# A change to a kernel

A Trainium2 kernel in raw Bass. Each change is traced through the code before it is run; then its result is given, and at the end why.

## The inputs

From the reference program:

~~~python
D_MODEL = 1024
BATCH = 1
SEQ = 512
DEPTH = 1
DEC_BATCH = 1
DEC_SEQ = 1024
PAST_LEN = 128
MIX_DIM = D_MODEL
POOL_WINDOWS = (2, 4, 8, 16)
N_POOL_GROUPS = len(POOL_WINDOWS)
POOL_DIM = MIX_DIM // 2
POOL_GROUP_DIM = POOL_DIM // N_POOL_GROUPS
N_HEADS = 8
QK_NOPE_DIM = 64
QK_ROPE_DIM = 32
V_HEAD_DIM = 64
ATTN_DIM = N_HEADS * V_HEAD_DIM
Q_LORA_RANK = 384
KV_LORA_RANK = 256
ROPE_THETA = 10000.0
Q_BLOCK = 128
IN_PROJ_DIM = POOL_DIM + Q_LORA_RANK + KV_LORA_RANK + QK_ROPE_DIM
N_EXPERTS = 16
CAPACITY_FACTOR = 2
FFN_HIDDEN = 512
LN_EPS = 1e-5
RMS_EPS = 1e-6
DEEPNORM_ALPHA = (2.0 * DEPTH) ** 0.25
DEEPNORM_BETA = (8.0 * DEPTH) ** -0.25
kernel_name = "hybrid_pool_mla_expert_choice_encoder"
_drawn_inputs = setup_inputs
def setup_inputs(seed: int = 0) -> dict:
    key = jax.random.key(seed)
    ks = jax.random.split(key, 24)
    f32 = jnp.float32
    L = DEPTH
    def nrm(k, shape, scale):
        return jax.random.normal(k, shape, f32) * scale
    return {
        "x_prompt": jax.random.normal(ks[0], (BATCH, SEQ, D_MODEL), f32),
        "x_sample": jax.random.normal(ks[1], (DEC_BATCH, DEC_SEQ, D_MODEL), f32),
        "ln_in_g": 1.0 + nrm(ks[2], (D_MODEL,), 0.02),
        "ln_in_b": nrm(ks[3], (D_MODEL,), 0.02),
        "w_in": nrm(ks[4], (L, D_MODEL, IN_PROJ_DIM), D_MODEL ** -0.5),
        "w_pool": nrm(ks[5], (L, N_POOL_GROUPS, POOL_GROUP_DIM, POOL_GROUP_DIM), POOL_GROUP_DIM ** -0.5),
        "pool_scale": 1.0 + nrm(ks[6], (L, POOL_DIM), 0.1),
        "q_norm_g": 1.0 + nrm(ks[7], (L, Q_LORA_RANK), 0.02),
        "w_uq": nrm(ks[8], (L, Q_LORA_RANK, N_HEADS * (QK_NOPE_DIM + QK_ROPE_DIM)), Q_LORA_RANK ** -0.5),
        "kv_norm_g": 1.0 + nrm(ks[9], (L, KV_LORA_RANK), 0.02),
        "w_ukv": nrm(ks[10], (L, KV_LORA_RANK, N_HEADS * (QK_NOPE_DIM + V_HEAD_DIM)), KV_LORA_RANK ** -0.5),
        "w_o": nrm(ks[11], (L, MIX_DIM, D_MODEL), MIX_DIM ** -0.5 * DEEPNORM_BETA),
        "ln1_g": 1.0 + nrm(ks[12], (L, D_MODEL), 0.02),
        "ln1_b": nrm(ks[13], (L, D_MODEL), 0.02),
        "w_router": nrm(ks[14], (L, D_MODEL, N_EXPERTS), D_MODEL ** -0.5),
        "w_gate": nrm(ks[15], (L, N_EXPERTS, D_MODEL, FFN_HIDDEN), D_MODEL ** -0.5),
        "w_up": nrm(ks[16], (L, N_EXPERTS, D_MODEL, FFN_HIDDEN), D_MODEL ** -0.5),
        "w_down": nrm(ks[17], (L, N_EXPERTS, FFN_HIDDEN, D_MODEL), FFN_HIDDEN ** -0.5 * DEEPNORM_BETA),
        "ln2_g": 1.0 + nrm(ks[18], (L, D_MODEL), 0.02),
        "ln2_b": nrm(ks[19], (L, D_MODEL), 0.02),
    }
def setup_inputs(seed=0):
    import zlib
    import numpy as np
    out = dict(_drawn_inputs(seed))
    spreads = {}
    factors = {'ln_in_b': 2.879,
     'q_norm_g': 8.0,
     'kv_norm_g': 8.0,
     'ln2_g': 24.351,
     'ln2_b': 23.88,
     'pool_scale': 4.472,
     'ln1_g': 2.677,
     'ln1_b': 3.73}
    for name, (base, spread) in spreads.items():
        noise = np.random.default_rng([zlib.crc32(name.encode()), seed]).standard_normal(out[name].shape)
        drawn = base * np.exp(spread * noise) if base else spread * noise
        out[name] = __import__('jax').numpy.asarray(drawn.astype(out[name].dtype))
    for name, factor in factors.items():
        out[name] = (out[name] * factor).astype(out[name].dtype)
    return out
~~~

## The kernel

This version passes the check below. Parts that the changes do not touch are left out, as marked.

~~~python
from contextlib import ExitStack
import concourse.bass as bass
from concourse import mybir
import numpy as np
F32, F32R, U32, I32 = mybir.dt.float32, mybir.dt.float32r, mybir.dt.uint32, mybir.dt.int32
ALU, ACT, AX = mybir.AluOpType, mybir.ActivationFunctionType, mybir.AxisListType
P = 128
D = 1024
S_SAMPLE, S_PROMPT = 1024, 512
T = S_SAMPLE + S_PROMPT
N_TILES = T // P
SAMPLE_TILES = S_SAMPLE // P
# ... lines 13 to 15 left out
QK = NOPE + ROPE
Q_RANK, KV_RANK = 384, 256
IN_DIM = POOL_DIM + Q_RANK + KV_RANK + ROPE
N_EXPERTS, FFN = 16, 512
# ... lines 20 to 23 left out
KD = D // P
# ... lines 25 to 38 left out
    for n, after in zip(numbers, numbers[1:] + [None]):
# ... lines 40 to 50 left out
def phase_project(nc, ident, dram, late, handed):
    with ExitStack() as ctx:
# ... lines 53 to 86 left out
        consts_loaded, ln_loaded = m.sem("a_consts_loaded"), m.sem("a_ln_loaded")
# ... lines 88 to 114 left out
        def _(sp):
# ... lines 116 to 144 left out
            def rows_of(t):
                name, t = ("x_sample", t) if t < SAMPLE_TILES else ("x_prompt", t - SAMPLE_TILES)
                return dram[name][t * P:(t + 1) * P, :]
# ... lines 148 to 240 left out
        def _(act):
# ... lines 242 to 256 left out
            def square(j, s):
                act.wait_ge(lat_done, 2 * (2 * j + s) + 1)
                act.wait_ge(sq_done, 2 * (2 * j + s))
                act.activation(squares[:, :], ps_lat[0][:, 0:Q_RANK], ACT.Square, scale=Q_RANK ** -0.5,
                               accum_out=mean_sq[:, s, 0:1]).then_inc(sq_done, 1)
                act.wait_ge(lat_done, 2 * (2 * j + s) + 2)
                act.wait_ge(sq_done, 2 * (2 * j + s) + 1)
                act.activation(squares[:, 0:KV_RANK], ps_lat[1][:, 0:KV_RANK], ACT.Square, scale=KV_RANK ** -0.5,
                               accum_out=mean_sq[:, s, 1:2]).then_inc(sq_done, 1)
# ... lines 266 to 270 left out
            def copy_latT(j, s):
# ... lines 272 to 278 left out
                act.activation(qT_hi[:, :, cols], qT[:, :, cols], ACT.Copy).then_inc(q_hi_done, 1)
            def copy_v(j, s, bank):
                act.wait_ge(v_done, 2 * j + s + 1)
                act.wait_ge(v_stored[s], 16 * j)
                act.activation(v_out[:, s, :, 0, :], bank[:, :].rearrange("p (h v) -> p h v", v=V_DIM), ACT.Copy).then_inc(v_hi_done, 1)
# ... lines 284 to 305 left out
            act.activation(handed.key_weights(w_hi), handed.wk_as_rows(), ACT.Copy).then_inc(handed.w_hi_done, 1)
            act.wait_ge(handed.wq_widened, 4)
            act.activation(handed.query_weights(w_hi), handed.wq_as_rows(), ACT.Copy).then_inc(handed.w_hi_done, 1)
# ... lines 309 to 315 left out
        def _(dve):
# ... lines 317 to 403 left out
            dve.wait_ge(ln_loaded, 16)
# ... lines 405 to 564 left out
def phase_attention(nc, ident, dram, late, handed):
    with ExitStack() as ctx:
# ... lines 567 to 598 left out
        neg_max = m.sb("neg_max", [P, 2, 2])
# ... lines 600 to 639 left out
        def _(sp):
            v_rows = dram["v"].rearrange("(t p) c -> p t c", p=P)
            def load_v(column, head):
                sp.dma_start(f32(v_parts[:, :, head, :, :].rearrange("p t a v -> p t (a v)")),
                             v_rows[:, :, bass.ds(column, 2 * V_DIM)]).then_inc(v_loaded[head], 16)
# ... lines 645 to 647 left out
            def load_rotary(head, cols, loaded):
                for part, to in (("hi", k_hi), ("lo", k_lo)):
                    sp.dma_start(f32(to[0:2 * ROPE, head, cols]), dram["krT_" + part][:, cols]).then_inc(loaded, 16)
# ... lines 651 to 673 left out
            def step(i, last=False):
                if last:
                    load_output_weights()
                if not last:
                    at = [sp.snap((i + 1) * 2 * size) for size in (QK, 1)]
# ... lines 679 to 742 left out
        def _(act):
            def round_key_weights(i):
                act.wait_ge(wk_loaded, 32 * (i + 1))
                act.wait_ge(k_done, 3 * i)
                act.activation(handed.key_weights(latent_hi), handed.wk_as_rows(), ACT.Copy).then_inc(w_hi_done, 1)
            def round_query_weights(i):
                act.wait_ge(wq_widened, 4 * (i + 1))
                act.wait_ge(q_done, BLOCKS * i)
                act.activation(handed.query_weights(latent_hi), handed.wq_as_rows(), ACT.Copy).then_inc(w_hi_done, 1)
            def round_q(i, b):
# ... lines 753 to 755 left out
                act.activation(q_hi[:, b % 2, :], q_work[:, :], ACT.Copy).then_inc(q_hi_done, 1)
            def round_probsT(i, n):
                unit = unit_of[n]
                for h in range(2):
                    act.wait_ge(o_done, UNITS * i + max(unit - 1, 0))
                    act.wait_ge(t_done, HALVES * i + 2 * n + h + 1)
                    act.activation(pT_hi[unit % 2][half_place(n, h)], ps_t[h][:, :].rearrange("p (k t) -> p k t", t=P),
                                   ACT.Copy).then_inc(t_hi_done, 1)
# ... lines 764 to 772 left out
            def copy_low(i, unit):
                act.wait_ge(o_done, UNITS * i + unit + 1)
                act.wait_ge(o_added, UNITS * i + max(unit - 1, 0))
                act.activation(o_low[:, unit % 2, :], ps_unit[unit][V_DIM:P, :], ACT.Copy).then_inc(o_low_copied, 1)
            def copy_inverses(i):
                act.wait_ge(inv_turned, i + 1)
                act.wait_ge(inv_stored, 16 * i)
                act.activation(inv_row[:, :], ps_q[inv_as_rows], ACT.Copy).then_inc(inv_copied, 1)
            def round_keys(i, blocks=range(3)):
                for blk in blocks:
                    act.wait_ge(k_done, 3 * i + blk + 1)
                    for head in range(2):
                        act.activation(k_hi[NOPE:P, head, blk * BLK:(blk + 1) * BLK],
                                       ps_k[blk][head * NOPE:(head + 1) * NOPE, :], ACT.Copy).then_inc(k_hi_done, 1)
# ... lines 787 to 819 left out
        def _(dve):
# ... lines 821 to 849 left out
            def rest_probsT(i, n):
# ... lines 851 to 855 left out
                for h in range(2):
                    dve.wait_ge(t_hi_done, HALVES * i + 2 * n + h + 1)
                    at = half_place(n, h)
                    nc.vector.tensor_tensor(pT_lo[unit % 2][at], ps_t[h][:, :].rearrange("p (k t) -> p k t", t=P),
                                            f32(pT_hi[unit % 2][at]), ALU.subtract).then_inc(t_lo_done, 1)
# ... lines 861 to 919 left out
        def _(pe):
# ... lines 921 to 990 left out
            def step(i, last=False):
# ... lines 992 to 1010 left out
                nc.tensor.transpose(ps_q[inv_as_rows], inv_sum[:, :, :].rearrange("p h t -> p (h t)"), ident[:, :]).then_inc(inv_turned, 1)
# ... lines 1012 to 1032 left out
class AttentionStart:
# ... lines 1034 to 1041 left out
    POOL_COLS, LATENT_COLS, REST_COLS = slice(0, 512), slice(512, 1024), slice(1024, 1024 + P)
    def queries(self, w, blk):
        return w[:, 3:6, self.POOL_COLS] if blk == 2 else w[:, 0:3, self.POOL_COLS if blk else self.LATENT_COLS]
    def keys(self, part, blk):
        if blk == 0:
            return self.first_keys[:, part * 1024:(part + 1) * 1024].rearrange("p (k t) -> p k t", k=KVT_)
        w = (self.w_hi, self.w_lo)[part]
# ... lines 1049 to 1063 left out
    def load_keys(self, sp, dram, blk):
        cols = slice(blk * 512, (blk + 1) * 512)
        for x, part in enumerate(("hi", "lo")):
            sp.dma_start(f32(self.keys(x, blk)), dram["kvT_" + part].rearrange("(k p) t -> p k t", p=P)[:, :, cols]).then_inc(self.kv_loaded[blk], 16)
    def load_queries(self, sp, dram, blk):
        cols = slice(blk * 512, (blk + 1) * 512)
        for part, w in (("hi", self.w_hi), ("lo", self.w_lo)):
            sp.dma_start(f32(self.queries(w, blk)), dram["qT_" + part].rearrange("(k p) t -> p k t", p=P)[:, :, cols]).then_inc(self.q_loaded[blk], 16)
    def load_weights(self, nc, sp, dram, q_column, head):
        w_q = dram["w_uq"].rearrange("(t p) (h c) -> p t (h c)", p=P, c=QK)
        w_k = dram["w_ukv"].rearrange("(t p) (h c) -> t p h c", p=P, c=NOPE + V_DIM)
        sp.dma_start(self.wq_raw[:, :, :, :].rearrange("p t h c -> p t (h c)"),
                     w_q[:, :, bass.ds(q_column, 2 * QK)]).then_inc(self.wq_loaded, 16)
        for k in range(KVT_):
            sp.dma_start(self.wk_raw[:, k, :, :], w_k[k][:, bass.ds(head, 2), 0:NOPE]).then_inc(self.wk_loaded, 16)
class ExpertWeights:
    CHUNK, HALF, N_CHUNKS = 2048, FFN // 2, 6
# ... lines 1081 to 1086 left out
        self.rows = [self.raw[t // 2][:, t % 2 * D:(t % 2 + 1) * D] for t in range(N_TILES)]
# ... lines 1088 to 1091 left out
    def load(self, sp, e, c):
        if c in self.DOWN:
            rows = slice((c - 4) * 2 * P, (c - 3) * 2 * P)
            src = self.dram["w_down"][bass.ds(e, 1), rows, :].rearrange("e (k p) d -> p (e k) d", p=P)
            dst = self.raw[c].rearrange("p (k d) -> p k d", d=D)
        else:
            w = self.dram["w_gate" if c in self.GATE else "w_up"]
            cols = slice(c // 2 * self.HALF, (c // 2 + 1) * self.HALF)
            src = w[bass.ds(e, 1), :, cols].rearrange("e (k p) f -> p (e k) f", p=P)
            dst = self.raw[c].rearrange("p (k f) -> p k f", f=self.HALF)
        sp.dma_start(dst, src).then_inc(self.loaded[c], 16)
def phase_mix(nc, ident, dram, route, experts, late, first_rows):
    with ExitStack() as ctx:
# ... lines 1105 to 1117 left out
        x1T = m.sb("x1T", [P, KD, P])
        GROUPS, STRIP = 4, 32
        w_router, add_groups = m.sb("w_router", [P, KD, STRIP]), m.sb("add_groups", [P, N_EXPERTS])
        logitsT, neg_max, e_logits = m.sb("logitsT", [P, P]), m.sb("router_neg_max", [P, 1]), m.sb("e_logits", [P, N_EXPERTS])
        e_sum, e_inv = m.sb("e_sum", [P, 1]), m.sb("e_inv", [P, 1])
        quarter = lambda x: slice(32 * x, 32 * x + N_EXPERTS)
        SAMPLE_LISTS, PROMPT_LISTS, ALL_LISTS = slice(0, 32 + N_EXPERTS), slice(64, 96 + N_EXPERTS), slice(0, 96 + N_EXPERTS)
        HALF_SAMPLE, HALF_PROMPT = S_SAMPLE // 2, S_PROMPT // 2
        affinity = m.sb("affinity", [P, ALL_LISTS.stop])
        affT = m.sb("affT_sample", [SAMPLE_LISTS.stop, HALF_SAMPLE])
        left = [m.sb(f"topk_left{s}", [ALL_LISTS.stop, HALF_SAMPLE]) for s in range(2)]
        value, index = m.sb("topk_value", [P, CAP_SAMPLE + CAP_PROMPT]), m.sb("topk_index", [P, CAP_SAMPLE + CAP_PROMPT], U32)
        lists = m.sb("topk_lists", [P, 2, P])
        turned_second = m.sb("topk_turned_second", [P, 2, 2, N_EXPERTS])
        first_wins, token_f = m.sb("topk_first_wins", [P, 2, N_EXPERTS]), m.sb("topk_token_f", [P, 2, N_EXPERTS])
        ps_mix = [m.ps(f"ps_mix{s}", (P, D)) for s in range(2)]
        ps_t = [m.ps(f"ps_x1T{s}") for s in range(2)]
        ps_r, ps_a = m.ps("ps_router"), m.ps("ps_affinity")
        consts_loaded, ln_loaded, filled = late.consts_loaded, m.sem("c_ln_loaded"), m.sem("c_filled")
# ... lines 1137 to 1146 left out
        wo_done, summed, stats_part, stats_done = m.sem("c_wo_done"), m.sem("c_summed"), m.sem("c_stats_part"), m.sem("c_stats_done")
        eps_added, rstd_done, centred, scaled, x1_done = (m.sem("c_" + x) for x in ("eps_added", "rstd_done", "centred", "scaled", "x1_done"))
        acc_done, groups_step = m.sem("c_acc_done"), m.sem("c_groups_step")
        x1_stored, acc_stored = [m.sem(f"c_x1_stored{s}") for s in range(2)], [m.sem(f"c_acc_stored{s}") for s in range(2)]
        t_done, t_copied, logits_done, logits_copied, logits_turned = (m.sem("c_" + x) for x in ("t_done", "t_copied", "logits_done", "logits_copied", "logits_turned"))
        r_max_done, r_exp_done, r_inv_done, r_aff_done, aff_turned, aff_copied = (
            m.sem("c_" + x) for x in ("r_max_done", "r_exp_done", "r_inv_done", "r_aff_done", "aff_turned", "aff_copied"))
        topk_step, lists_turned, lists_copied = m.sem("c_topk_step"), m.sem("c_lists_turned"), m.sem("c_lists_copied")
        values_listed = m.sem("c_values_listed")
# ... lines 1156 to 1162 stand in the diff
        def found_in(source, part):
            rows = quarter(part)
            got = source[rows, 0:CAP_SAMPLE] if part < 2 else source[rows, PROMPT_FIRST:PROMPT_FIRST + CAP_PROMPT]
            if part % 2:
                got = got[:, ::-1]
            return got if part < 2 else got.unsqueeze(1).to_broadcast([N_EXPERTS, 2, CAP_PROMPT])
        def list_row(x, part):
            to = lists[quarter(part), x, :]
            return to if part < 2 else to.rearrange("p (a c) -> p a c", a=2)
        block = ctx.enter_context(nc.Block())
        def steps(eng, step):
            for s in range(2):
                step(s)
            with eng.Fori(1, SAMPLE_TILES // 4 + 1) as i:
                for b in range(2):
                    step(2 * i + b, b)
            for s in range(SAMPLE_TILES // 2 + 2, N_TILES + 2):
                step(s)
        def has(s, lag):
            return not isinstance(s, int) or lag <= s < N_TILES + lag
        def rows_of(t):
            if not isinstance(t, int) or t < SAMPLE_TILES // 2:
                return quarter(0)
            return quarter(1 if t < SAMPLE_TILES else 2 if t < SAMPLE_TILES + 2 else 3)
        @block.sync
        def _(sp):
            def load_d(s, slot):
                sp.dma_start(d[slot], dram["dT"].rearrange("(k p) t -> p k t", p=P)[:, :, bass.ds(s * P, P)]).then_inc(d_loaded[slot], 16)
            def load_mix(s, slot):
                cols = bass.ds(s * P, P)
# ... lines 1193 to 1200 left out
            def load_x0(s, slot):
                sp.dma_start(x0[:, slot, :], dram["x0"][bass.ds(s * P, P), :]).then_inc(x0_loaded[slot], 16)
# ... lines 1203 to 1208 left out
            sp.dma_start(ln_g[:, :], dram["ln1_g"].partition_broadcast(P)).then_inc(ln_loaded, 16)
            sp.dma_start(ln_b[:, :], dram["ln1_b"].partition_broadcast(P)).then_inc(ln_loaded, 16)
            sp.wait_ge(filled, 7)
            sp.dma_start(w_router[:, :, 0:N_EXPERTS], dram["w_router"].rearrange("(k p) e -> p k e", p=P)).then_inc(ln_loaded, 16)
            load_x0(1, 1)
            def step(s, slot=None):
                slot = s % 2 if slot is None else slot
                if not isinstance(s, int) or s + 2 < N_TILES:
                    sp.wait_ge(mix_lo_done, s + 1)
                    sp.wait_ge(pool_done, s + 1)
                    if isinstance(s, int) and s + 2 == SAMPLE_TILES:
# ... lines 1220 to 1231 left out
                if has(s, 1):
                    t = s - 1
                    sp.wait_ge(x1_done, s)
                    sp.dma_start(dram["x1"][bass.ds(t * P, P), :], x1[:, 1 - slot, :]).then_inc(x1_stored[1 - slot], 16)
                    sp.wait_ge(acc_done, s)
                    sp.dma_start(dram["acc"][bass.ds(t * P, P), :], acc[:, 1 - slot, :]).then_inc(acc_stored[1 - slot], 16)
# ... lines 1238 to 1242 left out
        def _(pool):
# ... lines 1244 to 1246 left out
            pool.memset(affinity[:, :], 0.0).then_inc(filled, 1)
            pool.memset(left[(JOIN - 1) % 2][:, :], -1.0).then_inc(filled, 1)
            pool.memset(affT[:, :], -1.0).then_inc(filled, 1)
            pool.memset(lists[:, :, :], 0.0).then_inc(filled, 1)
            pool.memset(w_router[:, :, :], 0.0).then_inc(filled, 1)
            pool.wait_ge(filled, 7)
            strips = ident[:, :].rearrange("p (g c) -> p c g", g=GROUPS)[:, 0:N_EXPERTS, :]
            pool.tensor_tensor(add_groups[:, :], strips[:, :, 0], strips[:, :, 1], ALU.add).then_inc(groups_step, 1)
            for g in range(2, GROUPS):
                pool.wait_ge(groups_step, g - 1)
                pool.tensor_tensor(add_groups[:, :], add_groups[:, :], strips[:, :, g], ALU.add).then_inc(groups_step, 1)
            pool.wait_ge(ln_loaded, 48)
            def step(s, slot=None):
                slot = s % 2 if slot is None else slot
                if not has(s, 0):
# ... lines 1262 to 1276 left out
            for q, (rows, source) in enumerate(zip(first_rows.into, first_rows.sources(dram))):
                pool.wait_ge(lists_copied, q + 2)
                pool.indirect_dma_start(rows, None, source,
                                        bass.IndirectOffsetOnAxis(ap=route["rows"][q][:, 0:1], axis=0)).then_inc(first_rows.gathered[q], 16)
        @block.scalar
        def _(act):
            def round_attention(s, slot):
                act.wait_ge(mix_scaled, s + 1)
                if not isinstance(s, int) or s >= 2:
                    act.wait_ge(wo_done, s - 1)
                act.activation(mix_hi[:, slot, 4:8, :], mix_raw[:, slot, :, :], ACT.Copy).then_inc(mix_hi_done, 1)
            def round_pool(s, slot):
                act.wait_ge(pool_done, s + 1)
                act.activation(mix_hi[:, slot, 0:4, :], ps_t[0][:, :].rearrange("p (k t) -> p k t", t=P), ACT.Copy).then_inc(pool_hi_done, 1)
            for k in range(KD):
                act.wait_ge(w_loaded[k], 16)
                act.activation(w_hi[k], w_raw[k], ACT.Copy).then_inc(w_hi_done, 1)
                if k == 0:
                    round_pool(0, 0)
                elif k == 3:
                    round_attention(0, 0)
            def split_expert(c):
                act.wait_ge(wo_done, N_TILES)
                act.wait_ge(experts.loaded[c], 16)
# ... lines 1301 to 1313 stand in the diff
                if has(s, -1) and not (isinstance(s, int) and s + 1 >= N_TILES):
                    round_attention(s + 1, 1 - slot)
                    round_pool(s + 1, 1 - slot)
                if has(s, 1):
                    if not isinstance(s, int) or s >= 3:
# ... lines 1319 to 1328 stand in the diff
                            act.wait_ge(logits_done, s - 1)
# ... lines 1330 to 1335 stand in the diff
            act.wait_ge(topk_step, TOPK_STEPS - 4 - 1)
            for part in range(4):
                act.activation(list_row(1, part), found_in(value, part), ACT.Copy).then_inc(values_listed, 1)
        @block.vector
        def _(dve):
            def scale_attention(s, slot):
# ... lines 1342 to 1344 left out
            def rest_attention(s, slot):
                dve.wait_ge(mix_hi_done, s + 1)
                nc.vector.tensor_tensor(mix_lo[:, slot, 4:8, :], mix_raw[:, slot, :, :], f32(mix_hi[:, slot, 4:8, :]),
                                        ALU.subtract).then_inc(mix_lo_done, 1)
            def rest_pool(s, slot):
                dve.wait_ge(pool_hi_done, s + 1)
                nc.vector.tensor_tensor(mix_lo[:, slot, 0:4, :], ps_t[0][:, :].rearrange("p (k t) -> p k t", t=P),
                                        f32(mix_hi[:, slot, 0:4, :]), ALU.subtract).then_inc(pool_lo_done, 1)
            nc.vector.tensor_reduce(second_half[:, :], ident[:, CAP_PROMPT:2 * CAP_PROMPT], op=ALU.add, axis=AX.X).then_inc(half_known, 1)
            dve.wait_ge(consts_loaded, 32)
            nc.vector.tensor_tensor(w_pool, w_pool, pool_scale, ALU.mult).then_inc(wp_scaled, 1)
            for k in range(KD):
                dve.wait_ge(w_hi_done, k + 1)
                nc.vector.tensor_tensor(w_lo[k], w_raw[k], f32(w_hi[k]), ALU.subtract).then_inc(w_lo_done, 1)
                if k == 0:
                    rest_pool(0, 0)
                elif k == 3:
                    scale_attention(0, 0)
                    rest_attention(0, 0)
            scale_attention(1, 1)
            dve.wait_ge(ln_loaded, 48)
            dve.wait_ge(filled, 7)
            now, buffer, n_steps = affT, 0, 0
            def topk_round(r, rows, size, first=False, replace=(None, None)):
# ... lines 1369 to 1374 left out
                after = left[buffer]
                replaced, width = replace
                if replaced is not None:
                    nc.vector.match_replace(after[replaced, 0:width], value[replaced, 8 * r:8 * r + 8],
                                            now[replaced, 0:width], -1.0).then_inc(topk_step, 1)
                    n_steps += 1
                nc.vector.max_index(index[rows, 8 * r:8 * r + 8], eight, now[rows, 0:size]).then_inc(topk_step, 1)
                now, buffer = after, 1 - buffer
                n_steps += 2
# ... lines 1384 to 1400 stand in the diff
                    nc.vector.tensor_reduce(neg_max[:, :], ps_a[:, 0:N_EXPERTS], op=ALU.max, axis=AX.X, negate=True).then_inc(r_max_done, 1)
                if has(s, 2):
                    dve.wait_ge(r_exp_done, s - 1)
                    nc.vector.reciprocal(e_inv[:, :], e_sum[:, :]).then_inc(r_inv_done, 1)
# ... lines 1405 to 1410 stand in the diff
                        dve.wait_ge(acc_done, s - 1)
                        dve.wait_ge(x1_stored[slot], 16 * (s // 2) if isinstance(s, int) else 8 * (s - slot))
                    dve.wait_ge(x0_loaded[slot], 16 * (s // 2 + 1) if isinstance(s, int) else 8 * (s - slot) + 16)
                    dve.wait_ge(wo_done, s + 1)
                    nc.vector.scalar_tensor_tensor(out=x1[:, slot, :], in0=x0[:, slot, :], scalar=ALPHA, in1=ps_mix[slot][:, :],
                                                   op0=ALU.mult, op1=ALU.add).then_inc(summed, 1)
# ... lines 1417 to 1425 left out
                    dve.wait_ge(stats_done, s + 1)
                    nc.vector.scalar_tensor_tensor(out=x1[:, slot, :], in0=x1[:, slot, :], scalar=moments[:, slot, 0:1], in1=ln_g[:, :],
                                                   op0=ALU.subtract, op1=ALU.mult).then_inc(centred, 1)
                    if isinstance(s, int) and s == N_TILES - 1:
                        dve.wait_ge(x1_done, s)
                        dve.wait_ge(rstd_done, s + 1)
# ... lines 1432 to 1449 stand in the diff
            steps(dve, step)
            assert next(sample_rounds, None) is None
            dve.wait_ge(aff_copied, N_TILES)
            for r in range(JOIN, ROUNDS - 1):
                topk_round(r, ALL_LISTS, HALF_SAMPLE, replace=(ALL_LISTS, HALF_SAMPLE))
            topk_round(ROUNDS - 1, ALL_LISTS, HALF_SAMPLE, replace=(PROMPT_LISTS, HALF_PROMPT))
            for r in range(ROUNDS, JOIN + PROMPT_ROUNDS):
                topk_round(r, PROMPT_LISTS, HALF_PROMPT,
                           replace=(None, None) if r == JOIN + PROMPT_ROUNDS - 1 else (PROMPT_LISTS, HALF_PROMPT))
            n = n_steps
            dve.wait_ge(topk_step, n)
            for part, first_token in enumerate((0, HALF_SAMPLE, S_SAMPLE, S_SAMPLE + HALF_PROMPT)):
                to, got = list_row(0, part), found_in(index, part)
                if part == 0:
                    nc.vector.tensor_copy(to, got).then_inc(topk_step, 1)
                else:
                    nc.vector.tensor_scalar(to, got, float(first_token), None, ALU.add).then_inc(topk_step, 1)
            assert n + 4 == TOPK_STEPS
            dve.wait_ge(lists_turned, 1)
            by_list = lambda x: ps_r[:, x * P:(x + 1) * P].rearrange("p (q c) -> p q c", q=2)
            first, second = (lambda x: by_list(x)[:, :, 0:N_EXPERTS]), (lambda x: by_list(x)[:, :, 32:32 + N_EXPERTS])
            nc.vector.tensor_copy(turned_second[:, :, :, :], ps_r[:, 0:2 * P].rearrange("p (x q c) -> p x q c", x=2, q=2)[:, :, :, 32:32 + N_EXPERTS]).then_inc(merge_step, 1)
# ... lines 1472 to 1482 left out
            nc.vector.tensor_scalar(route["rows"][1], token_f[:, 1, :], 2.0, second_half[:, 0:1], ALU.mult, ALU.add).then_inc(lists_copied, 1)
        @block.tensor
        def _(pe):
# ... lines 1486 to 1490 left out
            def output_slices(s, slot, order):
                for n in order:
                    first = isinstance(s, int) and s == 0
                    k = (FIRST_ORDER if first else K_ORDER)[n]
                    if first:
                        pe.wait_ge(w_lo_done, n + 1)
                    for h in range(2):
                        cols = slice(h * 512, (h + 1) * 512)
                        last = three_passes(nc, ps_mix[slot][:, cols], mix_hi[:, slot, k, :], mix_lo[:, slot, k, :],
                                            w_hi[k][:, cols], w_lo[k][:, cols], n == 0, n == KD - 1)
                return last
            def step(s, slot=None):
                slot = s % 2 if slot is None else slot
                if has(s, 0):
# ... lines 1505 to 1508 left out
                    else:
                        pe.wait_ge(mix_lo_done, s + 1)
                    if not isinstance(s, int) or s >= 2:
                        pe.wait_ge(summed, s - 1)
                    output_slices(s, slot, range(0, 3))
# ... lines 1514 to 1543 stand in the diff
                        if not isinstance(s, int) or s >= 2:
                            pe.wait_ge(t_copied, 2 * (s - 1))
                        if h == 0 and not (isinstance(s, int) and s + 1 >= N_TILES):
                            pe.wait_ge(pool_lo_done, s + 2)
                        for k in range(4):
# ... lines 1549 to 1558 stand in the diff
            for x in range(2):
                last = nc.tensor.transpose(ps_r[:, x * P:(x + 1) * P], lists[:, x, :], ident[:, :])
            last.then_inc(lists_turned, 1)
class ExpertRows:
    def __init__(self, m):
        self.sample, self.prompt = m.sb("x_rows_sample", [CAP_SAMPLE, D]), m.sb("x_rows_prompt_halves", [P, D // 2])
# ... lines 1565 to 1568 left out
class OutputNorm:
    SUMS_ON_SCALAR = (2, 4, 6, 8, 10)
    ENDS_ON_VECTOR = (3, 6, 9, 11)
    def __init__(self, nc, m, dram, experts, g_wide, b_wide, unused):
        self.nc, self.dram = nc, dram
        self.rows = experts.rows
# ... lines 1575 to 1581 left out
        self.loaded_by_experts = [16 * N_EXPERTS if t < again else 0 for t in range(N_TILES)]
# ... lines 1583 to 1603 left out
    def store(self, sp, t):
        self.wait_y(sp, t)
        name, first = ("y_sample", 0) if t < SAMPLE_TILES else ("y_prompt", SAMPLE_TILES)
# ... lines 1607 to 1610 left out
    def deviations_and_sum(self, pool):
        def reciprocal_std(pair):
            at = slice(2 * pair, 2 * pair + 2)
            for t in (2 * pair, 2 * pair + 1):
                self.wait_stats(pool, t)
            pool.tensor_tensor(self.rstd[:, at], self.moments[:, at, 1], self.eps[:, :], ALU.add).then_inc(self.eps_added, 1)
            pool.wait_ge(self.eps_added, pair + 1)
            pool.tensor_tensor(self.rstd[:, at], self.rstd[:, at], self.half_neg[:, :], ALU.pow).then_inc(self.rstd_done, 1)
# ... lines 1619 to 1633 left out
    def widen(self, act, to, source):
        act.wait_ge(self.consts_loaded, 32)
        act.activation(to[:, :], source[:, :], ACT.Copy).then_inc(self.widened, 1)
    def sums(self, act, t):
# ... lines 1638 to 1640 left out
        act.activation(self.unused[:, :], a, ACT.Copy, scale=1.0 / D, accum_out=self.moments[:, t, 0:1]).then_inc(self.stats_by_scalar, 1)
        act.wait_ge(self.stats_by_scalar, done + 1)
        act.activation(self.minus_mean[:, t:t + 1], self.moments[:, t, 0:1], ACT.Copy, scale=-(D ** -0.5)).then_inc(self.stats_by_scalar, 1)
        act.wait_ge(self.stats_by_scalar, done + 2)
        act.activation(self.unused[:, :], a, ACT.Square, scale=D ** -0.5, bias=self.minus_mean[:, t:t + 1],
                       accum_out=self.moments[:, t, 1:2]).then_inc(self.stats_by_scalar, 1)
    def sums_and_scale(self, act):
        self.sums(act, 2)
        for t in range(N_TILES):
            if t not in self.ENDS_ON_VECTOR:
# ... lines 1651 to 1653 left out
                act.activation(y, y, ACT.Copy, scale=self.rstd[:, t:t + 1]).then_inc(self.scaled, 1)
# ... lines 1655 to 1694 left out
def phase_experts(nc, ident, dram, route, experts, first_rows, late):
    with ExitStack() as ctx:
# ... lines 1697 to 1700 left out
        CHUNK, HALF, N_CHUNKS = experts.CHUNK, experts.HALF, experts.N_CHUNKS
# ... lines 1702 to 1735 left out
        def _(sp):
# ... lines 1737 to 1743 left out
            sp.wait_ge(lo_done, N_CHUNKS * N_EXPERTS)
            sp.wait_ge(scattered[0], 16 * N_EXPERTS)
            for t in range(N_TILES):
                if t == SAMPLE_TILES:
                    sp.wait_ge(scattered[1], 16 * N_EXPERTS)
# ... lines 1749 to 1753 left out
        def _(pool):
            def pool_carrier():
                pool.tensor_tensor(carrier[:, :], zero[:, :], zero[:, :], ALU.add).then_inc(carried, 1)
            def copy_index(e):
                for q in range(2):
                    pool.tensor_copy(gather_at[q][:, :], route["rows"][q][:, bass.ds(e, 1)]).then_inc(index_copied, 1)
            def gather(q):
                pool.indirect_dma_start(first_rows.into[q], None, first_rows.sources(dram)[q],
                                        bass.IndirectOffsetOnAxis(ap=gather_at[q][:, 0:1], axis=0)).then_inc(gathered[q], 16)
# ... lines 1763 to 1781 left out
            def copy_lists(e, carriers):
# ... lines 1783 to 1788 left out
                for q in range(2):
                    pool.tensor_copy(scatter_at[q][:, :], route["token"][q][:, bass.ds(e, 1)]).then_inc(lists_copied, 1)
                    pool.tensor_copy(gate_now[q][:, :], route["gate"][q][:, bass.ds(e, 1)]).then_inc(lists_copied, 1)
# ... lines 1792 to 1815 left out
        def _(act):
            def split(e, c, reuse=True):
# ... lines 1818 to 1825 left out
                act.activation(w_hi[c][:, :], raw[c], ACT.Copy).then_inc(hi_done, 1)
            def round_x(e, pair):
                act.wait_ge(x_turned, 4 * e + pair + 1)
                act.activation(xT[:, pair:pair + 5:4, 0:N],
                               ps_turn[pair][:, :, 0:N], ACT.Copy).then_inc(x_hi_done, 1)
            def round_h(e, f):
                act.wait_ge(h_done, 4 * e + f + 1)
                act.activation(hT[:, f, 0:N], h[:, f % 2, :], ACT.Copy).then_inc(h_hi_done, 1)
            for pair in range(4):
                round_x(0, pair)
            def step(e, first=False, last=False):
                for f in range(FT):
                    act.wait_ge(g_done, 4 * e + f + 1)
                    act.activation(g2[:, f % 2, :], ps_g[:, N:2 * N], ACT.Copy).then_inc(g2_copied, 1)
# ... lines 1840 to 1844 left out
                    act.activation(u2[:, f % 2, :], ps_u[:, N:2 * N], ACT.Copy).then_inc(u2_copied, 1)
                    if last and f == 1:
                        act.wait_ge(x_lo_done, 4 * N_EXPERTS)
# ... lines 1848 to 1853 left out
                if last:
                    act.wait_ge(u_added, 4 * N_EXPERTS)
# ... lines 1856 to 1866 left out
                act.activation(y_s[:, :], ps_ys[:, :], ACT.Copy, scale=gate_now[0][:, :]).then_inc(ys_scaled, 1)
                act.wait_ge(yp_done, e + 1)
                act.activation(y_p_rest[:, :], ps_yp[CP:2 * CP, :], ACT.Copy, scale=gate_now[1][CP:2 * CP, :]).then_inc(yp_rest_scaled, 1)
# ... lines 1870 to 1873 left out
            act.wait_ge(ys_scaled, N_EXPERTS)
# ... lines 1875 to 1929 left out
        def _(pe):
            def turn_pair(e, pair):
# ... lines 1932 to 1938 left out
                nc.tensor.transpose(ps_turn[pair][:, :, P:P + CP], x_rows_p[:, pair * P:(pair + 1) * P], ident[:, :]).then_inc(x_turned, 1)
            def gate_or_up(ps, chunk, f, done, e=None):
                for k in range(KD):
                    if e is not None and k < 4:
                        pe.wait_ge(x_lo_done, 4 * e + k + 1)
                    at = slice(k * HALF + f % 2 * P, k * HALF + (f % 2 + 1) * P)
# ... lines 1945 to 2025 left out
def build(nc, phases="ABCD"):
# ... lines 2027 to 2035 left out
    with ExitStack() as ctx:
        m = Scope(nc, ctx)
        ident = m.sb("ident", [P, P])
        ident_zero = m.sem("ident_zero")
        with nc.Block() as block:
            @block.gpsimd
            def _(pool):
                pool.memset(ident[:, :], 0.0).then_inc(ident_zero, 1)
# ... lines 2044 to 2072 left out
~~~

## The check

Each version is built for the chip and then run in the instruction-level simulator with its race detector on. The run must end, and the outputs must be finite and agree with the reference within bounds. A version can fail by a data race, a semaphore race, a deadlock, NaN or inf, wrong values, a read of memory that it has not written, or a refusal by the build. The simulator fills memory that was never written with NaN and refuses most reads of bytes that still belong to an earlier tile.

## Change 1, to the kernel above

~~~diff
--- before.py
+++ after.py
@@ -1156,7 +1156,7 @@
         merge_step, half_known = m.sem("c_merge_step"), m.sem("c_half_known")
         FIRST_ORDER, K_ORDER = tuple(range(KD)), (4, 5, 6, 7, 0, 1, 2, 3)
         ROUNDS, PROMPT_ROUNDS = CAP_SAMPLE // 8, CAP_PROMPT // 8
-        EARLY_TOPK = {N_TILES - 3: (0, 2), N_TILES - 2: (1, 2), N_TILES - 1: (1, 1), N_TILES: (0, 3), N_TILES + 1: (0, 0)}
+        EARLY_TOPK = {N_TILES - 3: (3, 0), N_TILES - 2: (3, 0), N_TILES - 1: (3, 0), N_TILES: (3, 0), N_TILES + 1: (0, 0)}
         JOIN = sum(a + b for a, b in EARLY_TOPK.values())
         PROMPT_FIRST = 8 * JOIN
         TOPK_STEPS = 3 * (JOIN + PROMPT_ROUNDS) - 1 + 4
@@ -1301,13 +1301,14 @@
                 act.activation(experts.hi[c][:, :], experts.raw[c], ACT.Copy).then_inc(experts.hi_done, 1)
             def step(s, slot=None):
                 slot = s % 2 if slot is None else slot
+                if has(s, 2):
+                    act.wait_ge(r_max_done, s - 1)
+                    act.activation(e_logits[:, :], ps_a[:, 0:N_EXPERTS], ACT.Exp, bias=neg_max[:, :],
+                                   accum_out=e_sum[:, :]).then_inc(r_exp_done, 1)
                 if has(s, 1) and not (isinstance(s, int) and s == N_TILES):
                     act.wait_ge(rstd_done, s)
                     act.wait_ge(centred, s)
                     act.activation(x1[:, 1 - slot, :], x1[:, 1 - slot, :], ACT.Copy, scale=rstd[:, 1 - slot:2 - slot]).then_inc(scaled, 1)
-                if has(s, 2):
-                    act.wait_ge(logits_done, s - 1)
-                    act.activation(logitsT[:, :], ps_r[:, 0:P], ACT.Copy).then_inc(logits_copied, 1)
                 if isinstance(s, int) and s == N_TILES:
                     for c in range(2):
                         split_expert(c)
@@ -1319,10 +1320,6 @@
                         act.wait_ge(acc_stored[1 - slot], 16 * ((s - 1) // 2) if isinstance(s, int) else 8 * (s - 1 - (1 - slot)))
                     act.wait_ge(x1_done, s)
                     act.activation(acc[:, 1 - slot, :], x1[:, 1 - slot, :], ACT.Copy, scale=ALPHA).then_inc(acc_done, 1)
-                if has(s, 2):
-                    act.wait_ge(r_max_done, s - 1)
-                    act.activation(e_logits[:, :], ps_a[:, 0:N_EXPERTS], ACT.Exp, bias=neg_max[:, :],
-                                   accum_out=e_sum[:, :]).then_inc(r_exp_done, 1)
                 if has(s, 1):
                     for h in range(2):
                         if has(s, 2):
@@ -1330,6 +1327,8 @@
                         act.wait_ge(t_done, 2 * (s - 1) + h + 1)
                         act.activation(x1T[:, 4 * h:4 * h + 4, :], ps_t[h][:, :].rearrange("p (k t) -> p k t", t=P),
                                        ACT.Copy).then_inc(t_copied, 1)
+                    act.wait_ge(logits_done, s)
+                    act.activation(logitsT[:, :], ps_r[:, 0:P], ACT.Copy).then_inc(logits_copied, 1)
             steps(act, step)
             for c in range(2, experts.EARLY):
                 split_expert(c)
@@ -1384,17 +1383,13 @@
             sample_rounds = iter(range(JOIN))
             def early_topk(s, part):
                 if isinstance(s, int) and s in EARLY_TOPK:
-                    if part == 1 and s == N_TILES - 3:
+                    if part == 0 and s == N_TILES - 3:
                         dve.wait_ge(aff_copied, SAMPLE_TILES)
                     for _ in range(EARLY_TOPK[s][part]):
                         r = next(sample_rounds)
                         topk_round(r, SAMPLE_LISTS, HALF_SAMPLE, first=r == 0, replace=(SAMPLE_LISTS, HALF_SAMPLE))
             def step(s, slot=None):
                 slot = s % 2 if slot is None else slot
-                if has(s, -1) and not (isinstance(s, int) and s + 1 >= N_TILES):
-                    rest_attention(s + 1, 1 - slot)
-                    rest_pool(s + 1, 1 - slot)
-                early_topk(s, 0)
                 if has(s, 2):
                     dve.wait_ge(logits_turned, s - 1)
                     dve.wait_ge(r_exp_done, s - 2)
@@ -1405,6 +1400,22 @@
                     dve.wait_ge(r_inv_done, s - 1)
                     dve.wait_ge(aff_turned, s - 2)
                     nc.vector.tensor_scalar(affinity[:, rows_of(s - 2)], e_logits[:, :], e_inv[:, :], None, ALU.mult).then_inc(r_aff_done, 1)
+                if has(s, -1) and not (isinstance(s, int) and s + 1 >= N_TILES):
+                    rest_attention(s + 1, 1 - slot)
+                    rest_pool(s + 1, 1 - slot)
+                if has(s, 2):
+                    dve.wait_ge(aff_turned, s - 1)
+                    rows = rows_of(s - 2)
+                    if rows == quarter(0):
+                        to = affT[rows, bass.ds((s - 2) * P, P)]
+                    elif rows == quarter(1):
+                        at = (s - 2) * P - HALF_SAMPLE
+                        to = affT[rows, at:at + P]
+                    else:
+                        at = (s - 2 - SAMPLE_TILES) % 2 * P
+                        to = left[(JOIN - 1) % 2][rows, at:at + P]
+                    nc.vector.tensor_copy(to, ps_a[rows, P:2 * P]).then_inc(aff_copied, 1)
+                early_topk(s, 0)
                 if has(s, 0):
                     if not isinstance(s, int) or s >= 2:
                         dve.wait_ge(t_done, 2 * (s - 1))
@@ -1432,18 +1443,6 @@
                         dve.wait_ge(centred, s + 1)
                         nc.vector.scalar_tensor_tensor(out=x1[:, slot, :], in0=x1[:, slot, :], scalar=rstd[:, slot:slot + 1], in1=ln_b[:, :],
                                                        op0=ALU.mult, op1=ALU.add).then_inc(x1_done, 1)
-                if has(s, 2):
-                    dve.wait_ge(aff_turned, s - 1)
-                    rows = rows_of(s - 2)
-                    if rows == quarter(0):
-                        to = affT[rows, bass.ds((s - 2) * P, P)]
-                    elif rows == quarter(1):
-                        at = (s - 2) * P - HALF_SAMPLE
-                        to = affT[rows, at:at + P]
-                    else:
-                        at = (s - 2 - SAMPLE_TILES) % 2 * P
-                        to = left[(JOIN - 1) % 2][rows, at:at + P]
-                    nc.vector.tensor_copy(to, ps_a[rows, P:2 * P]).then_inc(aff_copied, 1)
                 if not isinstance(s, int) or s + 2 < N_TILES:
                     scale_attention(s + 2, slot)
                 early_topk(s, 1)
@@ -1514,30 +1513,15 @@
                     pe.wait_ge(pool_lo_done, s + 1)
                     output_slices(s, slot, range(3, 4))
                 if has(s, 2):
-                    pe.wait_ge(t_copied, 2 * (s - 1))
-                    for k in range(KD):
-                        g = k % GROUPS
-                        last = nc.tensor.matmul(ps_r[g * STRIP:(g + 1) * STRIP, 0:P], w_router[:, k, :], x1T[:, k, :],
-                                                start=k < GROUPS, stop=k >= KD - GROUPS, tile_position=(0, g * STRIP))
-                    last.then_inc(logits_done, 1)
+                    pe.wait_ge(r_aff_done, s - 1)
+                    rows = slice(0, rows_of(s - 2).stop)
+                    nc.tensor.transpose(ps_a[rows, P:2 * P], affinity[:, rows], ident[:, :]).then_inc(aff_turned, 1)
                 if has(s, -1) and not (isinstance(s, int) and s + 1 >= N_TILES):
                     pool_product(s + 1, 1 - slot)
                 if has(s, 0):
                     if isinstance(s, int) and s == 0:
                         pe.wait_ge(mix_lo_done, 1)
                     output_slices(s, slot, range(4, 6))
-                if has(s, 2):
-                    pe.wait_ge(aff_copied, s - 2)
-                    pe.wait_ge(logits_copied, s - 1)
-                if has(s, 0):
-                    output_slices(s, slot, range(6, 7))
-                if has(s, 2):
-                    nc.tensor.matmul(ps_a[:, 0:N_EXPERTS], logitsT[:, :], add_groups[:, :], start=True, stop=True).then_inc(logits_turned, 1)
-                if has(s, 0):
-                    output_slices(s, slot, range(7, KD)).then_inc(wo_done, 1)
-                if isinstance(s, int) and s == 1:
-                    pe.wait_ge(ln_loaded, 48)
-                    pe.wait_ge(groups_step, GROUPS - 1)
                 if has(s, 1):
                     pe.wait_ge(x1_done, s)
                     for h in range(2):
@@ -1549,10 +1533,25 @@
                             last = nc.tensor.transpose(ps_t[h][:, k * P:(k + 1) * P],
                                                        x1[:, 1 - slot, (4 * h + k) * P:(4 * h + k + 1) * P], ident[:, :])
                         last.then_inc(t_done, 1)
-                if has(s, 2):
-                    pe.wait_ge(r_aff_done, s - 1)
-                    rows = slice(0, rows_of(s - 2).stop)
-                    nc.tensor.transpose(ps_a[rows, P:2 * P], affinity[:, rows], ident[:, :]).then_inc(aff_turned, 1)
+                if has(s, 0):
+                    output_slices(s, slot, range(6, 7))
+                if isinstance(s, int) and s == 1:
+                    pe.wait_ge(ln_loaded, 48)
+                    pe.wait_ge(groups_step, GROUPS - 1)
+                if has(s, 1):
+                    pe.wait_ge(t_copied, 2 * s)
+                    for k in range(KD):
+                        g = k % GROUPS
+                        last = nc.tensor.matmul(ps_r[g * STRIP:(g + 1) * STRIP, 0:P], w_router[:, k, :], x1T[:, k, :],
+                                                start=k < GROUPS, stop=k >= KD - GROUPS, tile_position=(0, g * STRIP))
+                    last.then_inc(logits_done, 1)
+                if has(s, 0):
+                    output_slices(s, slot, range(7, KD)).then_inc(wo_done, 1)
+                if has(s, 1):
+                    if not isinstance(s, int) or s >= 2:
+                        pe.wait_ge(aff_copied, s - 1)
+                    pe.wait_ge(logits_copied, s)
+                    nc.tensor.matmul(ps_a[:, 0:N_EXPERTS], logitsT[:, :], add_groups[:, :], start=True, stop=True).then_inc(logits_turned, 1)
             steps(pe, step)
             pe.wait_ge(topk_step, TOPK_STEPS)
             pe.wait_ge(values_listed, 4)
~~~

### Trace

1. The hunks in order.
 - `EARLY_TOPK`: sample rounds move to part 0, and their number changes, so `JOIN`, `PROMPT_FIRST` and `TOPK_STEPS` change.
 - Scalar `step`: the Exp (`ps_a`, `neg_max`, `e_logits`, `e_sum`, `r_exp_done`) moves to the front. The `logitsT` copy moves to the end, under `has(s, 1)`, waiting on `logits_done >= s`.
 - Vector `early_topk`: the `aff_copied` wait moves to part 0.
 - Vector `step`: softmax first, then `rest_attention`/`rest_pool`, then the copy of `ps_a[rows, P:2P]`, then `early_topk(s, 0)`.
 - Tensor `step`: the affinity transpose goes before `pool_product`. Logits (`ps_r`, `x1T`) and their turn into `ps_a[:, 0:16]` run one step earlier, under `has(s, 1)`. A `t_copied` wait leaves with its old block.

2. Trip count. `steps` gives s = 0, 1, then the loop i = 1, 2 with b = 0, 1 (s = 2..5), then 6..13. `has(s, 1)` holds for s = 1..12 and `has(s, 2)` for 2..13, so each handles 12 tiles. Tile t now gets its logits in step t+1 and its softmax in step t+2.

3. First trip, s = 1. Tensor waits `x1_done >= 1`, turns tile 0 into `ps_t`, and runs slice 6. It waits `ln_loaded` 48 and `groups_step` 3, so `w_router` and `add_groups` are written before use. It then waits `t_copied >= 2`. Scalar supplies both copies after `t_done` 1 and 2, and then waits `logits_done >= 1`. Tensor increments that after the eight router matmuls, runs slice 7 (`wo_done`), and waits `logits_copied >= 1`. No `aff_copied` wait applies at s = 1, where nothing has been copied. The trip closes.

4. Could a middle trip, s = 4, form a cycle?
 - Vector waits `logits_turned >= 3`, given at the end of Tensor step 3, and `r_exp_done >= 2`, then raises `r_max_done` to 3.
 - Scalar step 4 begins with `act.wait_ge(r_max_done, s - 1)`, which is 3, and runs Exp. Vector passes `r_exp_done >= 3` and raises `r_aff_done` to 3.
 - Tensor passes `r_aff_done >= 3`, turns the affinity, and runs `pool_product(5)`. Scalar runs `round_attention(5)` (its `wo_done >= 4` comes from Tensor step 3) and `round_pool(5)`. Vector does both rests, then the copy, so `aff_copied` is 3.
 - Tensor's `pool_lo_done >= 6` is met by that rest. `x1_done >= 4` concerns tile 3, whose `centred` comes from Vector step 3 and whose scaling comes from Scalar step 4 before any `x1T` work.
 - `t_copied >= 8` is met by Scalar. Logits, slice 7 and `wo_done` 5 follow, and Vector's main part proceeds. `aff_copied >= 3` is already met.
 Placing `wo_done` behind the logits puts it behind the `r_aff_done`, `x1_done`, `pool_lo_done` and `t_copied` waits, each met above, so there is no cycle among printed lines. Several sync and gpsimd lines are left out, and nothing is guessed about them.

5. Does the removed `pe.wait_ge(t_copied, 2 * (s - 1))` expose `ps_t[0]`? It stood ahead of `pool_product(s + 1)`, which overwrites the bank Scalar reads for tile s-2. The new `pe.wait_ge(t_copied, 2 * s)` in step s-1 gives 2(s-1) earlier on the same queue. At s = 2 that is 2, waited in step 1. At s = 1 no x1 transpose has used the bank, and `pool_lo_done >= 2` before slice 3 covers the previous pool result. In the other direction, x1 transposes still wait `pool_lo_done, s + 2`. Closed by the relocated wait.

6. `ps_a` holds logits in columns 0:16 and turned affinities in 128:256 of one bank. The Trainium skill's PSUM page says accesses by two engines to one bank and quadrant collide even at disjoint columns, reads included, so the whole bank needs an order. The sequence is:
 - the matmul raises `logits_turned`, and Vector max reads;
 - `r_max_done`, and Scalar Exp reads;
 - `r_exp_done`, then reciprocal and scaling from SBUF;
 - `r_aff_done`, and Tensor transposes;
 - `aff_turned`, and Vector copies;
 - `aff_copied >= s - 1`, and Tensor's next logits turn.
 Every handover has a wait. The transpose may clear written bits, but it lands after Exp, and both matmuls into the bank are single complete groups. No collision.

7. The `logitsT` write in step s could run over step s-1's Tensor read. Scalar has waited `r_max_done >= s - 1`, and Vector raised that after `logits_turned >= s - 1`, so the read is complete. At s = 1 there was no earlier read. `ps_r` is rewritten only after Tensor's `logits_copied` wait of the previous step.

8. `e_logits` and `e_sum`: Exp for tile s-2 must follow Vector's scaling of tile s-3. Tensor step s-1 waits `r_aff_done >= s - 2` before its logits turn, and that turn leads through `logits_turned` and `r_max_done` to Exp. This orders the scaling's completion, not just its issue. `neg_max` is guarded by `r_exp_done, s - 2`, and `affinity` by `aff_turned, s - 2`.

9. `x1T`: Scalar keeps `act.wait_ge(logits_done, s - 1)` for `has(s, 2)`, meaning tiles 0..s-2 have been consumed before tile s-1 is written. Tensor reads after both halves. `mix_lo[1 - slot]` is rewritten after `mix_hi_done >= s + 2`, behind Scalar's `wo_done >= s`, so the old reads by Tensor have ended.

10. Top-k count. The old sum was 2+3+2+3+0 = 10; the new one is 3·4 = 12. The capacities follow from factor 2: 128 and 64, giving 16 and 8 rounds. `PROMPT_FIRST` becomes 96, and prompt columns are 96:160, inside the 192 of `value` and `index`. Is the buffer parity kept? (12-1) % 2 = 1, as before with 9 % 2. Round 11 writes `left[1]`, where the prompt affinities are put and which gpsimd pre-fills with -1. Joined rounds are 12..14, then 15, then prompt rounds 16..19, which is 20 in all. Steps are 3·20-1 = 59, so `TOPK_STEPS` is 63 and the assert holds. Scalar's wait for 58 still reaches the last round's maximum. `sample_rounds` yields 12 and is exhausted.

11. Are sample rounds ready at s = 9? Vector copies tile 7 (s-2) before `early_topk(9, 0)`, so `aff_copied` reaches 8 by its own preceding instruction, and the wait for `SAMPLE_TILES` is satisfiable. Had the copy stayed late, it would have hung there; it was moved ahead. Tiles 8..11 then write `left[1]` rows 64:80 and 96:112, while sample rounds touch rows 0:48. Joined rounds wait `aff_copied >= 12`.

12. Last trips.
 - At s = 11 Vector waits `x1_done >= 11`, tile 10, whose scaling is in Scalar step 11. From Vector step 11 that needs only `r_max_done >= 10`, raised earlier in the step.
 - At s = 12 Scalar runs Exp, splits two expert chunks behind `wo_done >= 12` (Tensor step 11), then copies tile 11. Tensor ends with `logits_turned` 12.
 - At s = 13 only softmax, affinity transpose and copy remain, so `aff_copied` is 12. The final transposes reuse `ps_r` after `logits_copied >= 12`.

13. Legality: no new operand form appears. The moved instructions keep their shapes and engines, and no space is added.

14. Weighing: no printed line gives a fault. The riskiest new access is `pool_product` into `ps_t[0]` without its former guard, closed by `pe.wait_ge(t_copied, 2 * s)` one step before. Next is the shared `ps_a` bank, closed by `pe.wait_ge(aff_copied, s - 1)`. The forecast is a pass, with residual doubt in the unprinted sync and gpsimd waits.

Verdict before the run: it passes the check (chance of passing: 89 in 100).

### Result

The version passed the check. It also gave the right result on a Trainium2 chip.

## Why change 1 passed

A near version deadlocked:

~~~text
DeadlockException: Deadlock detected!
simulate(): machine quiescent with 13 timeline(s) still parked — deadlock:
  Core 0: PE waits for DVE, DVE waits for ACT, ACT waits for PE.
  The program has branches, so an instruction said to be still to come may never run.
  Core 0: PE is stuck at I-7398 (Matmult, kernel.py:1517): c_r_aff_done (Sem169) is 0 and must be >= 1. DVE I-6783 (TensorScalarPtr, kernel.py:1405) would add 1, but comes 3 instructions after I-6778, where DVE is stuck; 9 more instructions would add to it.
  Core 0: DVE is stuck at I-6778 (TensorTensor, kernel.py:1350): c_pool_hi_done (Sem230) is 3 and must be >= 4. ACT I-6480
~~~

From that version to this one:

~~~diff
--- before.py
+++ after.py
@@ -1395,7 +1395,4 @@
                     dve.wait_ge(r_exp_done, s - 2)
                     nc.vector.tensor_reduce(neg_max[:, :], ps_a[:, 0:N_EXPERTS], op=ALU.max, axis=AX.X, negate=True).then_inc(r_max_done, 1)
-                if has(s, -1) and not (isinstance(s, int) and s + 1 >= N_TILES):
-                    rest_attention(s + 1, 1 - slot)
-                    rest_pool(s + 1, 1 - slot)
                 if has(s, 2):
                     dve.wait_ge(r_exp_done, s - 1)
@@ -1404,4 +1401,8 @@
                     dve.wait_ge(aff_turned, s - 2)
                     nc.vector.tensor_scalar(affinity[:, rows_of(s - 2)], e_logits[:, :], e_inv[:, :], None, ALU.mult).then_inc(r_aff_done, 1)
+                if has(s, -1) and not (isinstance(s, int) and s + 1 >= N_TILES):
+                    rest_attention(s + 1, 1 - slot)
+                    rest_pool(s + 1, 1 - slot)
+                if has(s, 2):
                     dve.wait_ge(aff_turned, s - 1)
                     rows = rows_of(s - 2)
~~~

The easiest place to break is the three-engine loop opened by moving the affinity transpose ahead of `pool_product(s + 1, 1 - slot)`. Tensor now waits `pe.wait_ge(r_aff_done, s - 1)` before it makes the next pool product. Vector must therefore raise `r_aff_done` before anything that needs that product. Here it does: the `tensor_scalar` into `affinity` stands before `rest_attention` and `rest_pool`, and its Exp on Scalar now opens the step, ahead of `round_pool`.

The near version left the two rests between `r_max_done` and the reciprocal. At s = 2 Vector stuck at I-6778, `rest_pool(3)`, with `c_pool_hi_done` 3 where 4 is needed. Tensor stuck at I-7398 with `c_r_aff_done` 0 where 1 is needed; I-6783, which would raise it, lies behind I-6778. Scalar closes the ring: `round_pool(3)` waits `pool_done >= 4`, likely raised in `pool_product`, whose body is not printed; the message is cut at that Scalar instruction, but says that ACT waits for PE.

In the kernel before the change the rests also came first, harmlessly, because Tensor ran `pool_product` before its `r_aff_done` wait. The rule comes from the code, confirmed by the message: no wait ahead of an engine's increment may depend on that increment.

The trace in hindsight. The forecast was right. Step 4 decided it: Vector "raises `r_aff_done` to 3" before Tensor runs `pool_product(5)` and Vector does both rests, the very order the near version lacked. Recounted: `JOIN` 10 to 12, 20 rounds, 59 steps, `TOPK_STEPS` 63. Step 14 ranked the `ps_t[0]` guard as riskiest, while the near run shows the ring in step 4 to be the tighter spot. Steps 4 and 12 rest on unprinted increments of `pool_done` and `x1_done`, and step 10 on the unprinted capacities and part of `topk_round`. The pass settles the doubt about sync and gpsimd waits for the simulator run; the correct chip run is separate evidence.

To carry over. When a wait on one engine is moved ahead of work that feeds other engines, check that the engine owing the increment issues it before any wait that depends on that work, following the chain through the third engine at the first trip where all are active.
